# A change to a kernel

A Trainium2 kernel in raw Bass. Each change is traced through the code before it is run; then its result is given, and at the end why.

## The inputs

From the reference program:

~~~python
D_MODEL = 1024
BATCH = 1
SEQ = 512
DEPTH = 2
GRID_W = 64
CTX_LEN = 256
INNER = 2 * D_MODEL
NA_HEADS = 16
NA_DIM = D_MODEL // NA_HEADS
NA_WIDTH = NA_HEADS * NA_DIM
NA_WIN_H = 8
NA_WIN_W = 16
ML_HEADS = 4
ML_DIM = D_MODEL // ML_HEADS
ML_WIDTH = ML_HEADS * ML_DIM
ML_CHUNK = 64
HG_HEADS = 16
HG_KDIM = 128
HG_VDIM = INNER // HG_HEADS
HG_KW = HG_HEADS * HG_KDIM
HG_VW = HG_HEADS * HG_VDIM
HG_CHUNK = 32
ROPE_BASE = 10000.0
EPS = 1e-6
N_AB = (DEPTH + 1) // 2
N_C = DEPTH // 2
AB_SIZES = (NA_WIDTH,) * 4 + (ML_WIDTH,) * 5 + (4 * ML_HEADS,)
C_SIZES = (HG_KW, HG_KW, HG_KW, HG_VW, HG_VW)
AB_IN = sum(AB_SIZES)
C_IN = sum(C_SIZES)
F32 = jnp.float32
DEPTH_2 = 1
CONV_WIDTH = 512
CONV_K = 3
N_HEADS = 8
HEAD_DIM = 64
ATTN_WIDTH = N_HEADS * HEAD_DIM
Q_BLOCK = 128
N_GROUPS = 4
EXPERTS_PER_GROUP = 8
N_EXPERTS = N_GROUPS * EXPERTS_PER_GROUP
TOP_K_IN_GROUP = 2
D_EXPERT = 256
IN_COLS = 3 * CONV_WIDTH + 3 * ATTN_WIDTH + N_HEADS + 2 * D_MODEL
def setup_inputs(seed=0):
    out = dict(first_inputs(seed))
    for name, value in second_inputs(seed + 1).items():
        if name != "x":
            out[name + "_2"] = value
    return out
def setup_inputs(seed=0):
    import zlib
    import numpy as np
    out = dict(_drawn_inputs(seed))
    spreads = {}
    factors = {'q_norm_a': 8.0,
     'k_norm_a': 8.0,
     'rpb_a': 25.435,
     'h_norm_b': 6.044,
     'lb_c': 4.504,
     'h_norm_c': 4.923,
     'norm1_w_2': 5.942,
     'b_forget_2': 37.48,
     'q_norm_w_2': 64.0,
     'k_norm_w_2': 64.0,
     'norm2_w_2': 28.477,
     'b_router_group_2': 59.367,
     'b_router_expert_2': 64.0}
    for name, (base, spread) in spreads.items():
        noise = np.random.default_rng([zlib.crc32(name.encode()), seed]).standard_normal(out[name].shape)
        drawn = base * np.exp(spread * noise) if base else spread * noise
        out[name] = jnp.asarray(drawn.astype(out[name].dtype))
    for name, factor in factors.items():
        out[name] = (out[name] * factor).astype(out[name].dtype)
    return out
~~~

## The kernel

This version passes the check below. Parts that the changes do not touch are left out, as marked.

~~~python
from contextlib import ExitStack
from itertools import islice
import numpy as np
import concourse.bass as bass
from concourse import mybir
F32 = mybir.dt.float32
I32 = mybir.dt.int32
U32 = mybir.dt.uint32
ALU = mybir.AluOpType
ACT = mybir.ActivationFunctionType
AX_X = mybir.AxisListType.X
P = 128
D = 1024
KD = D // P
SEQ, CTX = 512, 256
# ... lines 16 to 93 left out
def stage_attention_a(nc, a, k, yT):
# ... lines 95 to 103 left out
    with Stage(nc, "na") as s:
# ... lines 105 to 119 left out
        m_near, m_ctx, nm, sums, rinv = (s.sb(n, [P, NT, 2]) for n in ("m_near", "m_ctx", "nm", "sums", "rinv"))
# ... lines 121 to 125 left out
        NCH, CG, GATE = 512, 32, 2 * KD
# ... lines 127 to 139 left out
        w_in = [s.sem(f"w_in{u}") for u in range(2)]
# ... lines 141 to 178 left out
        with nc.Block() as block:
            @block.sync
            def _(sp):
                src = a["w_in_ab"][0].rearrange("(k p) n -> p k n", p=P)
                def load(g):
                    i, c = g
                    for seg in range(4):
                        sp.dma_start(w[c % 2][:, :, seg, :], src[:, :, bass.ds(i * (2 * P) + (c * P + seg * D), P)])\
                            .then_inc(w_in[c % 2], 16)
# ... lines 188 to 236 left out
            def _(pe):
                def project(g, j, half):
                    if half == 0:
                        if j == 0 and g is not OPENING:
                            pe.wait_ge(w_in[g[1] % 2], g[0] * 64 + (g[1] + 1) // 2 * 64)
# ... lines 242 to 258 left out
                def project_z(g, part):
                    if part == 0:
                        out, c0, n, src = scores[2][:, 0:CTX], SEQ, CTX, k["hT"]
                    else:
                        out, c0, n, src = proj[:, :], 0, SEQ, h_cols
                        pe.wait_ge(proj_free, at(g, 7, 7))
                    for kk in range(KD):
                        mm = pe.matmul(out, w[g[1] % 2][:, kk, 3, :], src[:, kk, c0:c0 + n], start=kk == 0, stop=kk == KD - 1)
# ... lines 267 to 314 left out
                def turn(g, last=False):
                    u = g[1] % 2
                    nxt = following(g)
                    def score(t):
# ... lines 319 to 324 left out
                        for ctx in range(2):
                            for h in range(2):
# ... lines 327 to 330 left out
                                elif near(t):
                                    c = 0
                                    for s0, s1 in KINDS[t][1]:
                                        n, k0 = (s1 - s0) * HALF, (t - 1) * P + s0 * HALF
# ... lines 335 to 388 left out
            def _(act):
# ... lines 390 to 439 left out
                def turn(g, last=False):
                    nxt = following(g)
                    def exps(t):
                        nw = near(t)
                        act.wait_ge(max_ready, at(g, NT, t + 1))
                        for h in range(2):
# ... lines 446 to 448 left out
                            ex = act.activation(p[t % 2][:, h, nw:nw + CTX], scores[2 + h][:, 0:CTX], ACT.Exp,
                                                bias=nm[:, t, h:h + 1], accum_out=sums[:, t, h:h + 1])
# ... lines 451 to 511 left out
            def _(dve):
# ... lines 513 to 529 left out
                def make_bias(g):
                    dve.wait_ge(u_flipped, at(g, 2, 2))
                    for h in range(2):
                        table = scores[h][:, 0:384].rearrange("p (a s c) -> p s a c", a=GRID_H, s=6)
                        for t in (0, 1, 3):
                            first, halves = KINDS[t]
                            for s0, s1 in halves:
                                to = slice(first, first + (s1 - s0) * HALF)
                                ad = dve.tensor_tensor(
                                    bias[:, h, to].rearrange("p (s a c) -> p s a c", s=s1 - s0, a=GRID_H), table[:, s0:s1],
                                    mask[:, to].rearrange("p (s a c) -> p s a c", s=s1 - s0, a=GRID_H), ALU.add)
# ... lines 541 to 552 left out
                def turn(g, last=False):
# ... lines 554 to 571 left out
                    def scale(t):
                        nw = near(t)
                        dve.wait_ge(exp_ready, at(g, NT, t + 1))
                        if nw:
                            dve.tensor_tensor(sums[:, t, :], sums[:, t, :], sums_near[:, t, :], ALU.add)
                            dve.drain()
                        dve.reciprocal(rinv[:, t, :], sums[:, t, :])
# ... lines 579 to 623 left out
def stage_mlstm(nc, a, k, yT):
# ... lines 625 to 632 left out
    NCH, CG = 512, 32
# ... lines 634 to 642 left out
    with Stage(nc, "ml") as s:
# ... lines 644 to 681 left out
        w_in = [s.sem(f"w_in{c}") for c in range(3)]
# ... lines 683 to 689 left out
        (zeroed, gates_ready, g_ready, ln_ready, a_ready, bm_ready, em_ready, rows_ready, rows_turned, cols_ready) = (
            s.sem(n) for n in ("zeroed", "gates_ready", "g_ready", "ln_ready", "a_ready", "bm_ready", "em_ready",
# ... lines 692 to 710 left out
        with nc.Block() as block:
            @block.sync
            def _(sp):
                src = a["w_in_ab"][0].rearrange("(k p) n -> p k n", p=P)
                def load(i, c):
                    for n, x in enumerate(SECTIONS[c]):
                        part = src[:, :, i * DH + x * D:i * DH + x * D + DH]
                        if c == 2:
                            for q in range(2):
                                sp.dma_start(w_oz[q][:, :, n * DH:(n + 1) * DH], part[:, q * KD // 2:(q + 1) * KD // 2, :])\
                                    .then_inc(w_in[c], 16)
                        else:
                            sp.dma_start(w[c][:, :, n * DH:(n + 1) * DH], part).then_inc(w_in[c], 16)
# ... lines 724 to 770 left out
            def _(pe):
# ... lines 772 to 781 left out
                def project(i, c, j):
# ... lines 783 to 787 left out
                    if j == 0 and loads_of(i, c):
                        pe.wait_ge(w_in[c], 16 * loads(c) * loads_of(i, c))
# ... lines 790 to 821 left out
                def score(i, n):
# ... lines 823 to 827 left out
                    for c0 in range(0, keys_of(n) * P, 512):
                        c1 = min(c0 + 512, keys_of(n) * P)
                        for b in range(KB):
                            mm = pe.matmul(s_ps[:, c0:c1], qT[i % 2][:, b, n * P:(n + 1) * P], kT[i % 2][:, b, c0:c1],
# ... lines 832 to 865 left out
                tr.then_inc(gates_ready, 1)
# ... lines 867 to 897 left out
            def _(act):
# ... lines 899 to 932 left out
                def decays(i, n):
# ... lines 934 to 938 left out
                    for d, ranges in enumerate(([fwd_range(n)], bwd_ranges(n))):
                        bias = k["m_cols"][:, n, d, i:i + 1]
                        for lo, hi in ranges:
                            for c0, c1, src in ((lo, min(hi, n * P), ab[d]),
                                                (max(lo, n * P), min(hi, (n + 1) * P), abd[d]),
                                                (max(lo, (n + 1) * P), hi, ab[d])):
                                if c0 < c1:
                                    act.activation(e[n % 2][d][:, c0:c1], src[:, c0:c1], ACT.Exp, bias=bias)
# ... lines 947 to 1046 left out
            def _(dve):
# ... lines 1048 to 1051 left out
                def rotate(i, j):
# ... lines 1053 to 1060 left out
                    for x in range(2):
# ... lines 1062 to 1067 left out
                        for r, op in enumerate((ALU.subtract, ALU.add)):
# ... lines 1069 to 1132 left out
                dve.wait_ge(gates_ready, 1)
# ... lines 1134 to 1141 left out
                dve.scalar_tensor_tensor(out=t1, in0=g, scalar=0.0, in1=t0, op0=ALU.min, op1=ALU.subtract)
# ... lines 1143 to 1150 left out
                dve.tensor_tensor(r_lf, r_i, b_sum, ALU.subtract)
# ... lines 1152 to 1203 left out
def stage_gla(nc, a, k, yT):
# ... lines 1205 to 1210 left out
    with Stage(nc, "gla") as s:
# ... lines 1212 to 1237 left out
        KH = KD // 2
        early, late = slice(0, HALF_TOK), slice(HALF_TOK, NTOK)
        h11, h12, h21, h22 = (k["hT"][:, c0:c0 + KH, to] for c0 in (0, KH) for to in (early, late))
        t1, t2, t3, t4 = (k["xs"][:, :, :].rearrange("p t d -> p (t d)")[:, n * KH * HALF_TOK:(n + 1) * KH * HALF_TOK]
                          .rearrange("p (c n) -> p c n", c=KH) for n in range(4))
        w11, w21, w12, w22 = (wf[:, c0:c0 + KH, x, :] for c0 in (0, KH) for x in range(2))
        sums = [spare_columns(k, 8 + 2 * n, 2).rearrange("p s (t c) -> p s t c", t=2) for n in range(4)]
        s1, s2, s3, s4 = ((lambda c, x=x: x[:, c // 2, c % 2, :]) for x in sums)
        lat = k["hT"][:, :, :].rearrange("p k (s n) -> p k s n", s=2)[:, :, :, 0:SEQ // 2]
        M1, M6, M2, M5, M7, M3, M4 = range(7)
        PRODUCTS = {M1: (0, lambda c: w11[:, c, :], h11), M6: (1, s2, t2), M2: (0, lambda c: w12[:, c, :], h21),
                    M5: (2, s1, t1), M7: (1, s3, t3), M3: (2, s4, h22), M4: (1, lambda c: w22[:, c, :], t4)}
# ... lines 1250 to 1256 left out
        m1_stored, sums_ready, turned_in, u2_ready, u3_ready, c22_ready, c12_ready, c21_ready = (s.sem(n) for n in (
            "m1_stored", "sums_ready", "turned_in", "u2_ready", "u3_ready", "c22_ready", "c12_ready", "c21_ready"))
# ... lines 1259 to 1283 left out
        with nc.Block() as block:
# ... lines 1285 to 1322 left out
            def _(pe):
                def project_f(h, m):
                    if m == M1 and h is not OPENING:
                        pe.wait_ge(wf_in, at(h, 32, 0))
                    if m == M6:
                        pe.wait_ge(sums_ready, at(h, 1, 1))
# ... lines 1329 to 1338 left out
                    for c in range(KH):
                        mm = pe.matmul(f_ps[b], left(c), right[:, c, :], start=m in OPENS and c == 0, stop=c == KH - 1,
# ... lines 1341 to 1371 left out
                cols = [k["modT"][:, c0:c0 + KD, n] for c0, n in ((MOD_L1 + 16, 0), (MOD_B2 + 16, 2), (MOD_B2 + 24, 2),
# ... lines 1373 to 1606 left out
            def _(pool):
# ... lines 1608 to 1614 left out
                def add_weights():
                    pool.tensor_tensor(sums[0], grid(w21), grid(w22), ALU.add)
                    pool.tensor_tensor(sums[2], grid(w11), grid(w21), ALU.subtract)
                    pool.drain()
                    pool.tensor_tensor(sums[1], sums[0], grid(w11), ALU.subtract)
                    pool.drain()
                    pool.tensor_tensor(sums[3], grid(w12), sums[1], ALU.subtract)
                    pool.drain().then_inc(sums_ready, 1)
# ... lines 1623 to 1632 left out
            def _(dve):
# ... lines 1634 to 1637 left out
                dve.tensor_tensor(t1, h12, h11, ALU.subtract)
                dve.drain()
                dve.tensor_tensor(t2, h22, t1, ALU.subtract)
                dve.tensor_tensor(t3, h22, h12, ALU.subtract)
                dve.drain()
                dve.tensor_tensor(t4, h21, t2, ALU.subtract)
# ... lines 1644 to 1802 left out
def stage_router(nc, a, k, o):
# ... lines 1804 to 1806 left out
    with Stage(nc, "router") as s:
# ... lines 1808 to 1831 left out
        with nc.Block() as block:
# ... lines 1833 to 1851 left out
            def _(dve):
# ... lines 1853 to 1870 left out
                dve.tensor_tensor(ex_g[:, :, :], lg[:, :, :], bc(mg, NG), ALU.subtract).then_inc(group_ready, 1)
# ... lines 1872 to 1887 left out
                dve.tensor_tensor(dv[:, :], v2[:, :], v1[:, :], ALU.subtract).then_inc(diff_ready, 1)
# ... lines 1889 to 1919 left out
                dve.tensor_tensor(base[:, :], upto[:, :], blocks[:, :], ALU.subtract)
# ... lines 1921 to 1926 left out
                dve.tensor_tensor(base[:, :], base[:, :], e64, ALU.subtract)
# ... lines 1928 to 1946 left out
                dve.tensor_tensor(at_pair[:, :, :], ge[:, :, 0:PAIRS], ge[:, :, 1:PAIRS + 1], ALU.subtract)
# ... lines 1948 to 1970 left out
        s.iota, s.before, s.table = s.sb("iota", [P, 8]), s.sb("before", [P, P]), s.sb("table", [P, 210])
# ... lines 1972 to 1982 left out
def stage_experts(nc, a, k, o, weights):
    FC = DE // P
    KH = KD // 2
    order = pair_order()
    with Stage(nc, "moe") as s:
# ... lines 1988 to 2004 left out
        with nc.Block() as block:
# ... lines 2006 to 2056 left out
            def _(pe):
                def turn_x(n):
# ... lines 2059 to 2063 left out
                    for c in range(KD):
                        tr = pe.transpose(x_ps[c // KH][:, c % KH * P:c % KH * P + P], columns[:, c, :], k["ident"][:, :])
# ... lines 2066 to 2091 left out
                for n in range(PAIRS):
# ... lines 2093 to 2103 left out
                    for c in range(KD):
                        if c == KH and n >= 1:
# ... lines 2106 to 2174 left out
PAIRS = MAIN + SPARE
# ... lines 2176 to 2217 left out
def stage_local(nc, a, k, yaT, ybT, spare, f_rows):
    HD, PAIRS, CH = 64, 4, 512 // P
    OFF = [0, 1, 3, 6]
    PACK = 10 * P
    COLUMN = {"x": 0, "b": 512, "c": 1024}
# ... lines 2223 to 2225 left out
    with Stage(nc, "loc") as s:
# ... lines 2227 to 2238 left out
        m, nm, sums, rinv = (s.sb(n, [P, PAIRS * LT, 2]) for n in ("m", "nm", "sums", "rinv"))
        flat = spare.rearrange("p c n -> p (c n)")
        g, t0, t1, cum, ones = (flat[0:8, n * SEQ:(n + 1) * SEQ] for n in range(5))
        c, s0, s1 = (flat[:, n * SEQ:(n + 1) * SEQ] for n in (5, 6, 4))
# ... lines 2243 to 2246 left out
        w_in, wc_in = [s.sem(f"w_in{x}") for x in range(2)], [s.sem(f"wc_in{x}") for x in range(3)]
# ... lines 2248 to 2268 left out
        with nc.Block() as block:
            @block.sync
            def _(sp):
                src = a["w_in_2"][0].rearrange("(k p) n -> p k n", p=P)
                def load_pair(i):
                    if i >= 2:
                        sp.wait_ge(proj_ready, place["qkv", i - 2, LT - 1] + 1)
                    for x in range(3):
                        c0 = 1536 + x * 512 + i * P
                        sp.dma_start(w[i % 2][:, :, x, :], src[:, :, c0:c0 + P]).then_inc(w_in[i % 2], 16)
                def load_conv(n):
# ... lines 2280 to 2282 left out
                    c0 = COLUMN[x] + chunk * P
                    sp.dma_start(wc[n % 3][:, :, :], src[:, :, c0:c0 + P]).then_inc(wc_in[n % 3], 16)
# ... lines 2285 to 2320 left out
            def _(pe):
# ... lines 2322 to 2339 left out
                def project(run):
# ... lines 2341 to 2344 left out
                    if kind == "qkv":
                        if j == 0:
                            pe.wait_ge(w_in[i % 2], 48 * (i // 2 + 1))
# ... lines 2348 to 2406 left out
            def _(act):
# ... lines 2408 to 2431 left out
                def exps(i, t):
                    x = i * LT + t
                    act.wait_ge(max_ready, x + 1)
                    for h in range(2):
                        ex = act.activation(p[:, h, 0:n_keys(t)], sc[:, h, 0:n_keys(t)], ACT.Exp, bias=nm[:, x, h:h + 1],
                                            accum_out=sums[:, x, h:h + 1])
# ... lines 2438 to 2480 left out
            def _(dve):
# ... lines 2482 to 2495 left out
                def take(run):
# ... lines 2497 to 2500 left out
                    elif j == "x":
# ... lines 2502 to 2507 left out
                        dve.scalar_tensor_tensor(out=s1, in0=u[:, 1:SEQ + 1], scalar=tap(i, 1), in1=s0, op0=ALU.mult, op1=ALU.add)
                        dve.drain()
                        dve.scalar_tensor_tensor(out=s0, in0=u[:, 2:SEQ + 2], scalar=tap(i, 2), in1=s1, op0=ALU.mult, op1=ALU.add)
# ... lines 2511 to 2525 left out
                def scale(i, t):
                    x = i * LT + t
                    dve.wait_ge(exp_ready, x + 1)
                    dve.reciprocal(rinv[:, x, :], sums[:, x, :])
# ... lines 2530 to 2549 left out
                dve.tensor_tensor(g, t0, t1, ALU.subtract)
# ... lines 2551 to 2565 left out
def stage_output_norm(nc, a, k, name, lhs, w_dram, chunks, tiles, gates, norms, home, ahead, hosted=None, reload=(),
                      places=tuple(range(NT)), keep=None):
    NCH, CG = 512, 32
    KH, NJ = KD // 2, len(tiles)
    PIECES = [2, 3, *range(4, chunks + 1, 2)]
# ... lines 2571 to 2577 left out
    with Stage(nc, name) as s:
        w = s.sb("w", [P, chunks - 2, D])
        gate, t = s.sb("gate", [P, len(gates), D]), [s.sb(f"t{u}", [P, D]) for u in range(2)]
        aw = [s.sb(f"aw{u}", [P, KH, NCH]) for u in range(3)]
# ... lines 2582 to 2586 left out
        w_in = {c: s.sem(f"w_in{c}") for c in PIECES[:-1]}
# ... lines 2588 to 2595 left out
        with nc.Block() as block:
            @block.sync
            def _(sp):
                src = w_dram.rearrange("(k p) n -> p k n", p=P)
                for c0, c1 in zip(PIECES, PIECES[1:]):
                    sp.dma_start(w[:, c0 - 2:c1 - 2, :], src[:, c0:c1, :]).then_inc(w_in[c0], 16)
# ... lines 2602 to 2605 left out
                for n, b in enumerate(blocks):
                    ada, c0 = a["w_ada_2"][0].rearrange("(k p) n -> p k n", p=P), (b - 12) * NCH
                    for q in range(2):
# ... lines 2609 to 2611 left out
                        sp.dma_start(aw[m % 3][:, :, :], ada[:, q * KH:(q + 1) * KH, c0:c0 + NCH]).then_inc(aw_in[m % 3], 16)
# ... lines 2613 to 2618 left out
            def _(pe):
# ... lines 2620 to 2622 left out
                def turn_xn(x):
# ... lines 2624 to 2627 left out
                    for b in range(KD):
                        tr = pe.transpose(tr_ps[b // KH][:, b % KH * P:(b % KH + 1) * P], t[x % 2][:, b * P:(b + 1) * P],
# ... lines 2630 to 2638 left out
                def modulations(n):
# ... lines 2640 to 2643 left out
                    for q in range(2):
                        m = 2 * n + q
                        pe.wait_ge(aw_in[m % 3], 16 * (m // 3 + 1))
                        for g in range(KH):
                            mm = pe.matmul(ada_ps[g * CG:(g + 1) * CG, :], lhs_c[:, q * KH + g, :], aw[m % 3][:, g, :],
# ... lines 2649 to 2654 left out
                for c in range(2, chunks):
                    if c in w_in:
                        pe.wait_ge(w_in[c], 16)
# ... lines 2658 to 2680 left out
            def _(act):
# ... lines 2682 to 2693 left out
                def modulate(x):
# ... lines 2695 to 2697 left out
                    for b in range(KH, KD):
                        src = tr_ps[1][:, (b - KH) * P:(b - KH + 1) * P]
# ... lines 2700 to 2734 left out
            def _(dve):
# ... lines 2736 to 2761 left out
                def modulate(x):
                    g, to = group_of(norms, tiles[x]), slice(places[tiles[x]] * P, (places[tiles[x]] + 1) * P)
                    mod, v = norms[g][3:]
                    for b in range(KH):
# ... lines 2766 to 2803 left out
def stage_start(nc, a, k):
    NCH, CG, NB = 512, 32, 4
    KH = KD // 2
    ORDER = (1, 0)
    nw, mod = ROW["norm_w"], MOD_L0
    with Stage(nc, "start") as s:
# ... lines 2810 to 2822 left out
        x_in, w_in = [s.sem(f"x_in{n}") for n in range(3)], [s.sem(f"w_in{n}") for n in range(NB)]
# ... lines 2824 to 2830 left out
        with nc.Block() as block:
            @block.sync
            def _(sp):
# ... lines 2834 to 2838 left out
                for n in range(NB):
                    b = 2 * ORDER[n // 2] + n % 2
                    sp.dma_start(w[n // 2][:, :, n % 2 * NCH:(n % 2 + 1) * NCH], src[:, :, b * NCH:(b + 1) * NCH])\
                        .then_inc(w_in[n], 16)
# ... lines 2843 to 2855 left out
            def _(pe):
                def turn_xn(t):
# ... lines 2858 to 2861 left out
                    for b in range(KD):
                        tr = pe.transpose(tr_ps[t % 2][b // KH][:, b % KH * P:(b % KH + 1) * P], xn[t % 2][:, b * P:(b + 1) * P],
                                          k["ident"][:, :])
                    tr.then_inc(turned, 1)
                def products(n):
                    pe.wait_ge(w_in[n], 16)
# ... lines 2868 to 2892 left out
            def _(act):
# ... lines 2894 to 2905 left out
                def store(t):
                    act.wait_ge(turned, t + 1)
                    act.activation(k["hT"][:, KH:KD, t * P:(t + 1) * P], tr_ps[t % 2][1][:, :].rearrange("p (b c) -> p b c", b=KH),
# ... lines 2909 to 2941 left out
            def _(dve):
# ... lines 2943 to 2950 left out
                def store(t):
                    dve.wait_ge(turned, t + 1)
                    dve.tensor_copy(k["hT"][:, 0:KH, t * P:(t + 1) * P], tr_ps[t % 2][0][:, :].rearrange("p (b c) -> p b c", b=KH))\
# ... lines 2954 to 2990 left out
                dve.tensor_tensor(lb_t[:, 0, :], lb[:, 0:16], lb_t[:, 2, :], ALU.subtract)
                dve.tensor_tensor(lb_t[:, 1, :], lb[:, 16:32], lb_t[:, 2, :], ALU.subtract)
# ... lines 2993 to 3022 left out
def stage_merge_out(nc, a, k, yaT, ybT, mergedT, o):
    KH, KQ = KD // 2, 4
    NL = 4 + NE
    with Stage(nc, "mo") as s:
        room = o.second
        wg, wo = ([x, y] for x, y in zip(merge_home(k), (room[:, 0:2048].rearrange("p (x k c) -> p x k c", x=2, k=KD),
                                                         room[:, 2048:3072].rearrange("p (x k c) -> p x k c", x=2, k=KQ))))
        NH = SEQ // 2
        e = [room[:, c0:c0 + 1024].rearrange("p (x c) -> p x c", x=4) for c0 in (6144, 11264)]
        m = room[:, 8192:9216].rearrange("p (x c) -> p x c", x=2)
        sums = [[room[:, c0 + x * 512:c0 + (x + 1) * 512].rearrange("p (k c) -> p k c", k=KH) for x in range(4)]
                for c0 in (3072, 9216)]
        h11, h12, h21, h22 = (k["hT"][:, c0:c0 + KH, to * NH:(to + 1) * NH] for c0 in (0, KH) for to in range(2))
# ... lines 3036 to 3050 left out
        w_in, w2_in, rows_in = [s.sem(f"w_in{n}") for n in range(2)], s.sem("w2_in"), s.sem("rows_in")
        m1_stored, sums_ready, turned_in, c11_ready, u2_ready, u3_ready, c22_ready, c12_ready, c21_ready = (
            s.sem(n) for n in ("m1_stored", "sums_ready", "turned_in", "c11_ready", "u2_ready", "u3_ready", "c22_ready",
                               "c12_ready", "c21_ready"))
        (gates_ready, pairs_ready, sig_ready, e_read, merged, products_ready, taken,
         added, squares_ready, means_ready, rstd_ready, h_ready, turned, stored_act, stored_dve, logits_ready,
         rows_saved) = (s.sem(n) for n in (
             "gates_ready", "pairs_ready", "sig_ready", "e_read", "merged",
             "products_ready", "taken", "added", "squares_ready", "means_ready", "rstd_ready", "h_ready", "turned",
             "stored_act", "stored_dve", "logits_ready", "rows_saved"))
        with nc.Block() as block:
            @block.sync
            def _(sp):
                src = a["w_in_2"][0].rearrange("(k p) n -> p k n", p=P)
                outs = [a[n][0].rearrange("(k p) n -> p k n", p=P) for n in ("w_out_conv_2", "w_out_attn_2")]
                def load(n):
                    if n >= 2:
                        sp.wait_ge(gates_ready, 7 * (n - 1))
                        sp.wait_ge(pairs_ready, 2 * (n - 1))
                    for x in range(2):
                        sp.dma_start(wg[n % 2][:, x, :, :], src[:, :, 3080 + x * D + n * P:3080 + x * D + (n + 1) * P])\
                            .then_inc(w_in[n % 2], 16)
                    for x in range(2):
                        sp.dma_start(wo[n % 2][:, x, :, :], outs[x][:, :, n * P:(n + 1) * P]).then_inc(w_in[n % 2], 16)
# ... lines 3075 to 3079 left out
                for src_r, c0, n in (("w_router_group_2", 0, 4), ("w_router_expert_2", 4, NE)):
                    sp.dma_start(o.w_route[:, :, c0:c0 + n], a[src_r][0].rearrange("(k p) n -> p k n", p=P))\
                        .then_inc(o.tables_in, 16)
                for src_r, c0, n in (("b_router_group_2", 0, 4), ("b_router_expert_2", 4, NE)):
                    sp.dma_start(o.b_route[:, c0:c0 + n], a[src_r].to_broadcast([P, n])).then_inc(o.tables_in, 16)
# ... lines 3085 to 3096 left out
            def _(pe):
# ... lines 3098 to 3100 left out
                def turn_h(x):
# ... lines 3102 to 3105 left out
                    for b in range(KD):
                        tr = pe.transpose(tr_ps[b // KH][:, b % KH * P:(b % KH + 1) * P], t[x % 2][:, b * P:(b + 1) * P],
# ... lines 3108 to 3116 left out
                def gate_product(n, m):
                    u = n % 2
                    s1, s2, s3, s4 = sums[u]
                    bank, left, right = {M1: (0, wg[u][:, 0, 0:KH, :], h11), M2: (0, wg[u][:, 0, KH:KD, :], h21),
                                         M6: (1, s2, t2), M5: (2, s1, t1), M7: (1, s3, t3), M3: (2, s4, h22),
                                         M4: (1, wg[u][:, 1, KH:KD, :], t4)}[m]
# ... lines 3123 to 3130 left out
                    if m == M6:
                        pe.wait_ge(turned_in, 1)
                        pe.wait_ge(sums_ready, n + 1)
# ... lines 3134 to 3137 left out
                    if m == M4:
                        pe.wait_ge(u3_ready, n + 1)
                    for c in range(KH):
                        mm = pe.matmul(acc[bank], left[:, c, :], right[:, c, :], start=m in OPENS and c == 0,
                                       stop=c == KH - 1, skip_group_check=m not in OPENS)
                    mm.then_inc(gates_ready, 1)
                def pair_product(n, x):
                    u, yy = n % 2, (yaT, ybT)[x]
                    if n >= 2:
                        pe.wait_ge(merged, n - 1)
                    for kk in range(KQ):
                        mm = pe.matmul(ps[u][2 + x][:, :], wo[u][:, x, kk, :], yy[:, kk, 0:SEQ], start=kk == 0,
                                       stop=kk == KQ - 1)
                    mm.then_inc(pairs_ready, 1)
                for n in range(KD):
                    if n >= 1:
                        pe.wait_ge(w_in[n % 2], 64 * ((n + 1) // 2))
                    for m in order(n):
                        if m in ("a", "b"):
                            pair_product(n, "ab".index(m))
                        else:
                            gate_product(n, m)
                pe.wait_ge(w2_in, 16)
                pe.wait_ge(merged, KD - 1)
                for c in range(KD):
                    if c == KD - 1:
                        pe.wait_ge(merged, KD)
                    for h in range(2):
                        mm = product(0, h, c)
                        if c == KD - 1:
                            mm.then_inc(products_ready, 1)
                pe.wait_ge(o.tables_in, 16 * 7)
                for x in range(1, LT):
                    for h in range(2):
                        if x >= 2:
                            pe.wait_ge(taken, 2 * (x - 2) + h + 1)
                        for c in range(KD):
                            mm = product(x, h, c)
                        mm.then_inc(products_ready, 1)
                        if h == 0:
                            turn_h(x - 1)
                    logits(x - 1)
                turn_h(LT - 1)
                logits(LT - 1)
            @block.scalar
            def _(act):
                def square(x, h):
                    act.wait_ge(added, 2 * x + h + 1)
                    act.activation(t[x % 2][:, h * 512:(h + 1) * 512], k["xs"][:, x, h * 512:(h + 1) * 512], ACT.Square,
                                   accum_out=ss[:, x, h:h + 1])
                    act.drain().then_inc(squares_ready, 1)
                def store(x):
                    act.wait_ge(h_ready, x + 1)
                    act.dma_start(k["xn_rows"][x * P:(x + 1) * P, :], t[x % 2][:, :]).then_inc(rows_saved, 16)
                    act.wait_ge(turned, x + 1)
                    act.activation(k["hT"][:, 0:KH, x * P:(x + 1) * P], tr_ps[0][:, :].rearrange("p (b c) -> p b c", b=KH),
                                   ACT.Copy).then_inc(stored_act, 1)
                for n in range(KD):
                    g = e[n % 2]
                    act.wait_ge(gates_ready, made(n, M1))
                    if n >= 2:
                        act.wait_ge(e_read, n - 1)
                    act.activation(g[:, 2, :], acc[0], ACT.Copy).then_inc(m1_stored, 1)
                    act.wait_ge(gates_ready, made(n, M2))
                    act.activation(g[:, 0, :], acc[0], ACT.Exp, scale=-1.0).then_inc(c11_ready, 1)
                    act.wait_ge(c12_ready, n + 1)
                    act.wait_ge(c22_ready, n + 1)
                    act.wait_ge(c21_ready, n + 1)
                    act.activation(g[:, 1:4, :], g[:, 1:4, :], ACT.Exp, scale=-1.0)
                    act.drain()
                    act.activation(g[:, :, :], g[:, :, :], ACT.Ln, bias=1.0)
                    act.drain()
                    act.activation(g[:, :, :], g[:, :, :], ACT.Exp, scale=-1.0).then_inc(sig_ready, 1)
                for x in range(LT):
                    for h in range(2):
                        square(x, h)
                        if h == 0 and x >= 1:
                            store(x - 1)
                store(LT - 1)
                act.wait_ge(rows_saved, 16 * LT)
# ... lines 3218 to 3243 stand in the diff
                    dve.wait_ge(gates_ready, made(n, M6))
                    dve.tensor_tensor(g[:, 1, :], b, g[:, 2, :], ALU.add).then_inc(u2_ready, 1)
                    dve.wait_ge(gates_ready, made(n, M7))
                    dve.tensor_tensor(g[:, 3, :], b, g[:, 2, :], ALU.add).then_inc(u3_ready, 1)
                    dve.drain()
                    dve.tensor_tensor(g[:, 3, :], c, g[:, 3, :], ALU.add).then_inc(c22_ready, 1)
                    dve.wait_ge(gates_ready, made(n, M3))
                    dve.tensor_tensor(g[:, 1, :], c, g[:, 1, :], ALU.add).then_inc(c12_ready, 1)
                    dve.wait_ge(gates_ready, made(n, M4))
                    dve.tensor_tensor(g[:, 2, :], b, g[:, 2, :], ALU.add).then_inc(c21_ready, 1)
                def add(x, h):
                    at = slice(h * 512, (h + 1) * 512)
                    dve.wait_ge(products_ready, 2 * x + h + 1)
                    if x >= 2 and h == 0:
                        dve.wait_ge(turned, x - 1)
                        dve.wait_ge(rows_saved, 16 * (x - 1))
                    dve.tensor_tensor(t[x % 2][:, at], o_ps[x % 2][h][:, :], row[0][:, at], ALU.mult).then_inc(taken, 1)
                    dve.drain()
                    dve.tensor_tensor(k["xs"][:, x, at], k["xs"][:, x, at], t[x % 2][:, at], ALU.add).then_inc(added, 1)
                def rows(x):
                    dve.wait_ge(squares_ready, 2 * x + 2)
                    dve.tensor_tensor(ms[:, x:x + 1], ss[:, x, 0:1], ss[:, x, 1:2], ALU.add)
                    dve.drain()
                    dve.tensor_scalar(ms[:, x:x + 1], ms[:, x:x + 1], 1.0 / D, EPS, ALU.mult, ALU.add).then_inc(means_ready, 1)
                    dve.wait_ge(rstd_ready, x + 1)
                    dve.scalar_tensor_tensor(out=t[x % 2][:, :], in0=k["xs"][:, x, :], scalar=rstd[:, x:x + 1], in1=row[1][:, :],
                                             op0=ALU.mult, op1=ALU.mult)
                    dve.drain()
                    dve.tensor_tensor(t[x % 2][:, :], t[x % 2][:, :], row[2][:, :], ALU.add).then_inc(h_ready, 1)
                def store(x):
                    dve.wait_ge(turned, x + 1)
                    dve.tensor_copy(k["hT"][:, KH:KD, x * P:(x + 1) * P], tr_ps[1][:, :].rearrange("p (b c) -> p b c", b=KH))\
                        .then_inc(stored_dve, 1)
                def take_logits(x):
                    dve.wait_ge(logits_ready, x + 1)
                    dve.tensor_tensor(o.lg[:, x, :], lg_ps[:, x * 64:x * 64 + 4], o.b_route[:, 0:4], ALU.add)
                    dve.tensor_tensor(o.le[:, x, :, :].rearrange("p g e -> p (g e)"), lg_ps[:, x * 64 + 4:x * 64 + NL],
                                      o.b_route[:, 4:NL], ALU.add)
                dve.tensor_tensor(t1, h12, h11, ALU.subtract)
                dve.drain()
                dve.tensor_tensor(t2, h22, t1, ALU.subtract)
                dve.tensor_tensor(t3, h22, h12, ALU.subtract)
# ... lines 3286 to 3293 stand in the diff
                        up = dve.tensor_tensor(m[:, x, :], ps[n % 2][2 + x][:, :],
                                               e[n % 2][:, 2 * x:2 * x + 2, :].rearrange("p s c -> p (s c)"), ALU.mult)
                    up.then_inc(e_read, 1)
                    dve.drain()
                    dve.tensor_tensor(mergedT[:, n, 0:SEQ], m[:, 0, :], m[:, 1, :], ALU.add).then_inc(merged, 1)
                dve.wait_ge(o.tables_in, 16 * 7)
                dve.wait_ge(rows_in, 16 * 4)
                for x in range(LT):
                    for h in range(2):
                        add(x, h)
                        if h == 0 and x >= 1:
                            store(x - 1)
                    rows(x)
                    if x >= 1:
                        take_logits(x - 1)
                store(LT - 1)
                take_logits(LT - 1)
def stages(nc, a, k):
    y_tile = lambda c, j: k["yT"][:, c, j * P:(j + 1) * P]
    wide = lambda name, c0, n: a[name][0].rearrange("(k p) n -> p k n", p=P)[:, :, c0:c0 + n]
    return [
        lambda: stage_start(nc, a, k),
        lambda: stage_attention_a(nc, a, k, k["yT"]),
        lambda: stage_mlstm(nc, a, k, k["yT"]),
        lambda: stage_output_norm(nc, a, k, "out_a", y_tile, a["w_out_ab"][0], INNER // P, range(NT),
                                  [(GATE_L0, 0, LT), (GATE_L0_CTX, LT, CT)],
                                  [(0, LT, ROW["norm_w"] + KD, MOD_L1, 0), (LT, CT, ROW["norm_w"] + KD, MOD_L1, 1)],
                                  lambda c, h: out_a_half(k, c, h), [(first_f(k)[:, :, x, :], wide("w_in_c", (1 + x) * INNER, P), True) for x in range(2)],
                                  {(1, 1, 0): 12, (1, 1, 8): 13, (2, 0, 0): 14, (2, 0, 8): 15, (2, 1, 0): 16, (2, 1, 8): 17,
                                   (3, 0, 8): 18, (3, 1, 8): 19, (4, 0, 8): 20, (4, 1, 8): 21, (5, 0, 8): 22, (5, 1, 0): 23},
                                  [(k["xs"][:, 0:LT, :], a["x"][0].rearrange("(t p) d -> p t d", p=P)),
                                   (k["xs"][:, LT:NT, :], a["ctx"][0].rearrange("(t p) d -> p t d", p=P))],
                                  GLA_TILE, k["x_rows"]),
        lambda: stage_gla(nc, a, k, k["yT"]),
        lambda: stage_output_norm(nc, a, k, "out_c", y_tile, a["w_out_c"][0], INNER // P, range(LT),
                                  [(GATE_L1, 0, LT)], [(0, LT, ROW["norm1_w_2"], MOD_B2, 2)],
                                  lambda c, h: out_c_home(k, c, h),
                                  [(forget_home(k)[0], wide("w_in_2", 3072, 8), False),
                                   (forget_home(k)[1], a["b_forget_2"].rearrange("a n -> n a"), False)],
                                  reload=[(k["xs"][:, 0:LT, :], k["x_rows"].rearrange("(t p) d -> p t d", p=P))]),
        lambda: stage_local(nc, a, k, k["yT"][:, 0:4, :], k["yT"][:, 4:8, :], k["yT"][:, 8:16, :], k["f_rows"]),
        lambda: stage_moe(nc, a, k),
    ]
def constants():
    f = np.float32
    c = {"ident": np.eye(P, dtype=f), "flip": np.zeros((P, P), f)}
    half = COLS // 2
    for r in range(GRID_H):
        for ci in range(COLS):
            c["flip"][(GRID_H - 1 - r) * COLS + COLS - 1 - ci, (ci // half * GRID_H + r) * half + ci % half] = 1
    col = np.arange(GRID_W)
    start = np.clip(col - WIN_W // 2, 0, GRID_W - WIN_W)
    kinds = []
    for t, halves in ((0, (2, 3, 4, 5)), (1, (2, 3, 4, 1)), (3, (0, 1, 2, 3))):
        m = np.zeros((2, GRID_H, half, len(halves), GRID_H, half), f)
        for ci in range(COLS):
            q = COLS * t + ci
            for n, x in enumerate(halves):
                kc = COLS * (t - 1) + half * x + np.arange(half)
                ok = (kc >= start[q]) & (kc < start[q] + WIN_W)
                m[ci // half, :, ci % half, n, :, ~ok] = NEG
        kinds.append(m.reshape(P, -1))
    c["na_mask"] = np.concatenate(kinds, axis=1)
    freqs = (f(10000.0) ** (-np.arange(64, dtype=f) / f(64))).astype(f)
    t = np.arange(SEQ)
    ang = np.stack([(t // GRID_W).astype(f)[:, None] * freqs, (t % GRID_W).astype(f)[:, None] * freqs], axis=1)
    tiles = ang.reshape(LT, P, 2, 64).transpose(1, 0, 2, 3)
    c["rope_cos"] = np.cos(tiles).astype(f)
    c["rope_sin"] = np.sin(tiles).astype(f)
    i = np.arange(P)
    c["tri"] = np.stack([np.where(i[None] > i[:, None], NEG, 0), np.where(i[None] < i[:, None], NEG, 0)], axis=1).astype(f)
    d = i[:, None] ^ i[None]
    c["level_masks"] = np.stack([(d >= w) & (d < 2 * w) for w in HG_LEVELS if w < P], axis=1).astype(np.int32)
    c["causal"] = np.concatenate([np.where(np.arange((n + 1) * P)[None] > n * P + i[:, None], NEG, 0)
                                  for n in range(LT)], axis=1).astype(f)
    c["before"] = (i[:, None] < i[None]).astype(f)
    one = np.ones((P, 1), f)
    codes = np.arange(2 * LT)[None] * P + i[:, None] - NO_CODE
    c["route_table"] = np.concatenate([one * np.arange(P), one * np.arange(PAIRS + 1) * P, codes, one * np.arange(NE) * CAP,
                                       one * np.arange(2 * SPARE), i[:, None]], axis=1).astype(f)
# ... lines 3374 to 3419 left out
~~~

## The check

Each version is built for the chip and then run in the instruction-level simulator with its race detector on. The run must end, and the outputs must be finite and agree with the reference within bounds. A version can fail by a data race, a semaphore race, a deadlock, NaN or inf, wrong values, a read of memory that it has not written, or a refusal by the build. The simulator fills memory that was never written with NaN and refuses most reads of bytes that still belong to an earlier tile.

## Change 1, to the kernel above

~~~diff
--- before.py
+++ after.py
@@ -3218,26 +3218,26 @@
             @block.gpsimd
             def _(pool):
                 pool.memset(half[:, :], -0.5)
-                for n in range(KD):
-                    u = n % 2
-                    s1, s2, s3, s4 = sums[u]
-                    w11, w12, w21, w22 = (wg[u][:, x, c0:c0 + KH, :] for x in range(2) for c0 in (0, KH))
-                    if n >= 1:
-                        pool.wait_ge(w_in[u], 64 * ((n + 1) // 2))
-                    if n >= 2:
-                        pool.wait_ge(gates_ready, 7 * (n - 1))
-                    pool.tensor_tensor(s1, w21, w22, ALU.add)
-                    pool.tensor_tensor(s3, w11, w21, ALU.subtract)
-                    pool.drain()
-                    pool.tensor_tensor(s2, s1, w11, ALU.subtract)
-                    pool.drain()
-                    pool.tensor_tensor(s4, w12, s2, ALU.subtract)
-                    pool.drain().then_inc(sums_ready, 1)
                 for x in range(LT):
                     pool.wait_ge(means_ready, x + 1)
                     pool.tensor_tensor(rstd[:, x:x + 1], ms[:, x:x + 1], half[:, :], ALU.pow).then_inc(rstd_ready, 1)
             @block.vector
             def _(dve):
+                def weight_sums(n):
+                    u = n % 2
+                    s1, s2, s3, s4 = sums[u]
+                    w11, w12, w21, w22 = (wg[u][:, x, c0:c0 + KH, :] for x in range(2) for c0 in (0, KH))
+                    if n >= 1:
+                        dve.wait_ge(w_in[u], 64 * ((n + 1) // 2))
+                    if n >= 2:
+                        dve.wait_ge(gates_ready, 7 * (n - 1))
+                    dve.tensor_tensor(s1, w21, w22, ALU.add)
+                    dve.tensor_tensor(s3, w11, w21, ALU.subtract)
+                    dve.drain()
+                    dve.tensor_tensor(s2, s1, w11, ALU.subtract)
+                    dve.drain()
+                    dve.tensor_tensor(s4, w12, s2, ALU.subtract)
+                    dve.drain().then_inc(sums_ready, 1)
                 def gate_sums(n):
                     g, (_, b, c) = e[n % 2], acc
                     dve.wait_ge(m1_stored, n + 1)
@@ -3286,8 +3286,11 @@
                 dve.drain()
                 dve.tensor_tensor(t4, h21, t2, ALU.subtract)
                 dve.drain().then_inc(turned_in, 1)
+                weight_sums(0)
                 for n in range(KD):
                     gate_sums(n)
+                    if n + 1 < KD:
+                        weight_sums(n + 1)
                     dve.wait_ge(sig_ready, n + 1)
                     dve.wait_ge(pairs_ready, 2 * n + 2)
                     for x in range(2):
~~~

### Trace

1. The diff, in order.
 - gpsimd: `memset(half, -0.5)` and the `rstd` loop stay. The eight-trip loop goes, with its waits on `w_in[u]` and `gates_ready`, its 24 `pool.drain()` calls (three a trip) and the increment of `sums_ready`.
 - vector: `weight_sums(n)` is new, with the same operands `wg[u]` and `sums[u]`, and its `sums_ready` increment on a DVE drain.
 - vector body: `weight_sums(0)` follows the `turned_in` drain; `weight_sums(n + 1)` stands between `gate_sums(n)` and the wait on `sig_ready`, for n = 0 to 6.

2. Counts of `sums_ready`. The calls are `weight_sums(0)` and `weight_sums(1..7)`, eight increments. PE waits `sums_ready, n + 1` at M6, so 1 to 8. The counts agree.

3. Can DVE block PE before M6? For n = 0, `weight_sums(0)` comes before `gate_sums(0)`, so M6 of trip 0 can go. For n = 1, M6 needs 2, supplied after `gate_sums(0)` and before the merge of 0. For n = 7, it needs 8, supplied in DVE trip 6. Each supply precedes the `gate_sums(n)` that waits for M6. No circle here.

4. Can the new waits circle through the loads? `weight_sums(1)` waits `w_in[1] >= 64`; load 1 has no product wait. `weight_sums(2)`, in DVE trip 1, waits `w_in[0] >= 64*(3//2) = 64` and `gates_ready >= 7`. Load 2 waits `gates_ready 7` and `pairs_ready 2`, all PE work of trip 0, and pair products with n < 2 have no `merged` wait. `weight_sums(4)`, in DVE trip 3, waits `w_in[0] >= 128` and `gates_ready >= 21`; load 4 needs `pairs_ready 6`, whose pair products of trip 2 need `merged >= 1`. Three merges are done by then. `weight_sums(7)`, trip 6, waits `w_in[1] >= 256` and `gates_ready >= 42`; load 7 needs `pairs_ready 12`, hence trip 5's `merged >= 4`, with six already made. The printed lines close the cycle question. Lines 3075 to 3079 and 3123 to 3130 are left out and are not used.

5. Are the buffers of `sums[u]` free? `weight_sums(n + 1)` overwrites slots last read by PE in trip n-1, and `gates_ready >= 7n` covers all seven products of that trip. In `room`, `sums[0]` is columns 3072 to 5120, `sums[1]` 9216 to 11264, `e` 6144 to 7168 and 11264 to 12288, `m` 8192 to 9216. Nothing overlaps. Closed.

6. Can load n+2 overwrite `wg[u]` while DVE reads it, or move `w_in[u]` past the waited value? Load n+2 waits `gates_ready 7*(n+1)`, which includes M6 of trip n, which needs `sums_ready n+1`, posted on the drain after all four sums of trip n. Both the reads and the `w_in` wait lie before it. Closed by that chain.

7. DVE dependences inside the function. s1 is drained before s2 reads it, and s2 is drained before s4 reads it; s3 is independent. The operands are all SBUF with full partitions, legal on VectorE. The neighbours are `g[:, 2, :]` written last in `gate_sums`, which `weight_sums` does not touch, and the merge, which reads `e` only after `sig_ready`. `m` is rewritten a trip later behind further drains. No DVE hazard appears.

8. What did the removed pool block carry besides sums? The pool queue is now:
 `pool.memset(half[:, :], -0.5)`
 `pool.wait_ge(means_ready, 1)`
 `pool.tensor_tensor(rstd[:, 0:1], ms[:, 0:1], half[:, :], ALU.pow)`.
 The pow reads the bytes that the memset wrote. Before the change, the drain following s1 and s3 of trip 0 already ordered the memset ahead of everything later, and 23 more followed. All 24 are gone, and no drain remains in this block.

9. Does the wait on `means_ready` order the pair instead? Its increment is on the DVE `tensor_scalar` of `rows(x)`, which depends on `squares_ready` from ACT and, through the products, on PE. Formerly that chain passed through `sums_ready`, posted by a pool drain, so it also implied the memset. Now `sums_ready` comes from DVE. The memset carries no `then_inc`, and nothing after it on the pool queue increments a semaphore before the first pow, so no engine learns of its completion by then; the first wait proves nothing about `half`.

10. Is program order on the pool enough? The Trainium skill's GPSIMD Engine Reference says an instruction's completion gates whatever waits on its semaphore and does not hold back the next Pool instruction. Its stale-read warning concerns partitions written by a different core. Here the `[P, 1]` memset and pow use the same partitions per core, so a stale value on silicon is not shown; in time the memset finishes long before `rows(0)`. The check, however, asks for an ordering, and the kernel's own pool code drains between a writer and a dependent reader (s1 to s2, s2 to s4). The `half` write and read have neither a drain nor a semaphore between them.

11. Forecast. The DVE move keeps its counts, buffers and drains in order. The exposed pair is the `half` memset against the first pow, unordered on every schedule since the drains left with the loop. The race detector should report it before any output is compared. The remaining doubt is whether the detector accepts same-engine pool order for this pair.

Verdict before the run: it fails with a data race (chance of passing: 15 in 100).

### Result

The version failed with a data race.

~~~text
RaceCondition: Single-core race (core 0)
READ(mo_half) without proper synchronization with prior op WRITE(mo_half) which is Pool instruction #290, but this READ is only synchronized with Pool instructions through #289.
Prior Instruction I-18568 :  PL Memset out=[dt.float32@mo_half_set:[[1, 128], [1, 1]]] mode=Const constant=3204448256 
Current Instruction I-18570 :  PL TensorTensor wait:S[mo_means_ready]>=1 out=[dt.float32@mo_rstd_set:[[4, 128], [1, 1]]] in=[dt.float32@mo_ms_set:[[4, 128], [1, 1]], dt.float32@mo_half_set:[[1, 128], [1, 1]]] op=AluOpType.pow  update:S[mo_rstd_ready]++1
~~~

## Trying a fix

Steps 8 to 10 found this fault. The message's write of `mo_half`, Pool instruction #290, is their memset; the read I-18570 is the pow, whose wait on `mo_means_ready` at 1 covers Pool only through #289. A repair must supply a pool drain after the memset.

~~~diff
--- before.py
+++ after.py
@@ -3219,4 +3219,5 @@
             def _(pool):
                 pool.memset(half[:, :], -0.5)
+                pool.drain()
                 for x in range(LT):
                     pool.wait_ge(means_ready, x + 1)
~~~

The drain stands between the memset and every pow, so each read of `half` comes after the write has completed, as the removed loop's drains ensured. It changes no semaphore count and waits on no other engine, so it brings no deadlock. The remaining risk is a second fault behind the first, perhaps among the moved sums and the left-out lines; the trace's steps 2 to 7 make that unlikely. Chance of passing: 88 in 100.

The patched version passed the check.

The run confirms that the added `pool.drain()` cures the race, and that the moved sums pass in the simulator; the patched version was not run on a chip. The whole move is kept. The paragraph before the patch is too strict where it says "A repair must supply a pool drain": an increment on the memset with a Pool wait for it before the first pow would also order the pair.

## Why change 1 failed

The rule, from the race report: a Pool read needs synchronization with an earlier Pool write to the same bytes, and queue order does not count. Before the change, the first `pool.drain()` of the weight-sum loop protected the pair, standing between the memset and the pow.

On a chip, harm is unlikely. The Trainium skill's GPSIMD Engine Reference warns of a reader on a different Q7 core than the writer; here memset and pow start at the same partition over 128, so each core reads what it wrote itself. The pow also comes only after all eight merge trips. That assessment is not run.

The trace in hindsight. The forecast was right. Steps 8 and 9 decided it, and they hold. The result settles the doubt left in step 11, whether the detector accepts same-engine Pool order for this pair: it does not. The pass of the patched version, with one drain added, also agrees with steps 2 to 7 on the counts, the load cycle, buffer reuse and the DVE drains, in the simulator only. Step 4 says too much with "The printed lines close the cycle question": no call of `load` is printed, and lines 3123 to 3130 of `gate_product` are left out, so for those the conclusion rests on the pass of the patched version.

To carry over. When a block is moved off the Pool queue, list the drains that leave with it and check each remaining Pool write and later read across that place, small constants such as `half` included. A wait on another engine's semaphore covers such a write only if its chain includes the write's completion, for instance by an increment on the write or through a drain after it on the same queue.
